# A change to a kernel

A Trainium2 kernel in Tile for eight cores. Each change is traced through the code before it is run; then its result is given, and at the end why.

## The inputs

From the reference program:

~~~python
D_MODEL = 1024
BATCH = 1
SEQ = 512
DEPTH = 2
CHUNK = 64
D_FF = 2816
SSD_WIDTH = D_MODEL // 2
SSD_HEAD_DIM = 64
SSD_HEADS = SSD_WIDTH // SSD_HEAD_DIM
SSD_GROUPS = 2
SSD_STATE = 64
SSD_CONV = 4
SSD_CONV_DIM = SSD_WIDTH + 2 * SSD_GROUPS * SSD_STATE
HG_WIDTH = D_MODEL - SSD_WIDTH
HG_HEADS = 8
HG_VAL_HEAD = HG_WIDTH // HG_HEADS
HG_KEY_HEAD = 64
HG_KEY_DIM = HG_HEADS * HG_KEY_HEAD
HG_CHUNK = 16
D_MIX = SSD_WIDTH + HG_WIDTH
D_PROJ = SSD_WIDTH + SSD_CONV_DIM + SSD_HEADS + 2 * HG_KEY_DIM + 2 * HG_WIDTH
NORM_EPS = 1e-6
kernel_name = "hymba_ssd_hgrn2_macaron_trunk"
_drawn_inputs = setup_float32
def setup_float32(seed: int = 0) -> dict:
    key = jax.random.key(0)
    ks = jax.random.split(key, 24)
    f32 = jnp.float32
    def nrm(k, shape, fan_in):
        return jax.random.normal(k, shape, f32) * (fan_in ** -0.5)
    def gain(k, shape):
        return 1.0 + 0.05 * jax.random.normal(k, shape, f32)
    u = jax.random.uniform(ks[11], (DEPTH, SSD_HEADS), f32)
    dt0 = jnp.exp(u * (jnp.log(0.1) - jnp.log(0.001)) + jnp.log(0.001))
    dt_bias = dt0 + jnp.log(-jnp.expm1(-dt0))
    return {
        "x": jax.random.normal(ks[0], (BATCH, SEQ, D_MODEL), f32),
        "ffn1_norm": gain(ks[1], (DEPTH, D_MODEL)),
        "ffn1_w_gate": nrm(ks[2], (DEPTH, D_MODEL, D_FF), D_MODEL),
        "ffn1_w_up": nrm(ks[3], (DEPTH, D_MODEL, D_FF), D_MODEL),
        "ffn1_w_down": nrm(ks[4], (DEPTH, D_FF, D_MODEL), D_FF),
        "mix_norm": gain(ks[5], (DEPTH, D_MODEL)),
        "w_in": nrm(ks[6], (DEPTH, D_MODEL, D_PROJ), D_MODEL),
        "ssd_conv_w": nrm(ks[7], (DEPTH, SSD_CONV, SSD_CONV_DIM), SSD_CONV),
        "ssd_conv_b": 0.02 * jax.random.normal(ks[8], (DEPTH, SSD_CONV_DIM), f32),
        "ssd_dt_bias": dt_bias,
        "ssd_a_log": jnp.log(jax.random.uniform(ks[9], (DEPTH, SSD_HEADS), f32, 1.0, 16.0)),
        "ssd_d": gain(ks[10], (DEPTH, SSD_HEADS)),
        "ssd_norm_w": gain(ks[12], (DEPTH, SSD_WIDTH)),
        "hg_lb_logits": 0.5 * jax.random.normal(ks[13], (DEPTH, HG_KEY_DIM), f32),
        "hg_norm_w": gain(ks[14], (DEPTH, HG_VAL_HEAD)),
        "w_out": nrm(ks[15], (DEPTH, D_MIX, D_MODEL), D_MIX),
        "ffn2_norm": gain(ks[16], (DEPTH, D_MODEL)),
        "ffn2_w_gate": nrm(ks[17], (DEPTH, D_MODEL, D_FF), D_MODEL),
        "ffn2_w_up": nrm(ks[18], (DEPTH, D_MODEL, D_FF), D_MODEL),
        "ffn2_w_down": nrm(ks[19], (DEPTH, D_FF, D_MODEL), D_FF),
        "final_norm": gain(ks[20], (D_MODEL,)),
    }
def setup_float32(seed=0):
    import zlib
    import numpy as np
    out = dict(_drawn_inputs(seed))
    spreads = {}
    factors = {'ssd_conv_b': 2.851}
    for name, (base, spread) in spreads.items():
        noise = np.random.default_rng([zlib.crc32(name.encode()), seed]).standard_normal(out[name].shape)
        drawn = base * np.exp(spread * noise) if base else spread * noise
        out[name] = __import__('jax').numpy.asarray(drawn.astype(out[name].dtype))
    for name, factor in factors.items():
        out[name] = (out[name] * factor).astype(out[name].dtype)
    return out
def setup_inputs():
    return {k: jnp.asarray(v).astype(jnp.bfloat16) for k, v in setup_float32(0).items()}
~~~

## The kernel

This version passes the check below. Parts that the changes do not touch are left out, as marked.

~~~python
import numpy as np
import ml_dtypes
import concourse.bass as bass
from concourse import mybir
BF = mybir.dt.bfloat16
F32 = mybir.dt.float32
ACTF = mybir.ActivationFunctionType
ALU = mybir.AluOpType
EPS = 1e-6
SHARD = ("core_a", "core_b", "hbm")
NH = 2
HT = 512 // NH
TS = HT // 8
NB = HT // 128
FT = [(0, 128), (128, 128), (256, 96)]
# ... lines 16 to 27 left out
def _consts():
# ... lines 29 to 31 left out
    c[:, C_TRI:C_TRI + 128] = i[:, None] <= i[None, :]
    c[:, C_STR:C_STR + 128] = i[:, None] > i[None, :]
    c[:, C_NEG:C_NEG + 128] = -29952.0 * (i[:, None] > i[None, :])
    c[:, C_M16:C_M16 + 128] = (i[:, None] <= i[None, :]) & (i[:, None] // 16 == i[None, :] // 16)
    c[:64, C_NORM:C_NORM + 64] = 1.0 / 64
    c[64:, C_NORM:C_NORM + 64] = 1.0 / 256
# ... lines 38 to 52 stand in the diff
    V, A, P, SP, G = nc.vector, nc.scalar, nc.tensor, nc.sync, nc.gpsimd
    act = A.activation
    mm = P.matmul
    pid = nc.partition_id()
    grp = pid // 4
    groups = [list(range(8))]
    with tc.sbuf_pool(name="w", bufs=1) as wp, tc.sbuf_pool(name="k", bufs=2) as kp, \
            tc.psum_pool(name="ps", bufs=1) as pp:
        cst = wp.tile([128, C_N], BF, name="cst")
        rows = wp.tile([56, 128], BF, name="rows")
        rowb = wp.tile([R_N, 128], BF, name="rowb")
        xrow = wp.tile([64, 1024], BF, name="xrow")
        scb = wp.tile([128, 3, 2], BF, name="scb")
        identt = wp.tile([128, 128], BF, name="identt")
        ones1kt = wp.tile([128, 128], BF, name="ones1kt")
        onest = wp.tile([128, 64], BF, name="onest")
        onesf = wp.tile([128, 128], F32, name="onesf")
        epsc = wp.tile([128, 1], F32, name="epsc")
        ident, ones1k = identt[:], ones1kt[:]
        A.preload_act_table_set("natural_log_exp_and_others")
        cdram = nc.inline_tensor(_consts(), name="cst_tab")
        for h in range(NH):
            SP.dma_start(out=xrow[h * TS:(h + 1) * TS, :], in_=ins["x"][0, bass.ds(pid * TS + h * HT, TS), :])
        for n, nm in enumerate(("ffn1_norm", "mix_norm", "ffn2_norm")):
            A.dma_start(out=rows[n * 16:n * 16 + 16, :], in_=ins[nm][:, :].rearrange("l (k p) -> (l k) p", p=128))
        A.dma_start(out=rows[48:56, :], in_=ins["final_norm"][:].rearrange("(k p) -> k p", p=128))
        G.memset(identt[:], 0.0)
        G.affine_select(out=identt[:], in_=identt[:], compare_op=ALU.not_equal, fill=1.0, base=0,
                        pattern=[[-1, 128]], channel_multiplier=1)
        V.memset(ones1kt[:], 1.0 / 1024)
        V.memset(epsc[:], EPS)
        V.memset(onesf[:], 1.0)
        V.memset(onest[:], 1.0)
        brow = wp.tile([1, 2, 2, 128], BF, name="brow")
        oner = wp.tile([1, HT], BF, name="oner")
        V.memset(brow[:], 0.0)
# ... lines 89 to 102 stand in the diff
            d = wp.tile([128, 3, 1024], BF, name=f"wd{l}{n}")
            wg = [ins[f"ffn{n}_w_{nm}"][l].rearrange("(k p) f -> p k f", p=128) for nm in ("gate", "up")]
            for j in range(2):
                for k in range(0, 8, 4):
                    load(g[:, k:k + 4, j * 352:j * 352 + 352], wg[j][:, k:k + 4, :])
            wd = ins[f"ffn{n}_w_down"]
# ... lines 109 to 112 left out
        def load_mix(l):
            m = wp.tile([128, 8, 513], BF, name=f"wm{l}")
# ... lines 115 to 117 left out
            for dst, src in cols:
                load(m[:, :, dst:dst + 64], w[:, :, bass.ds(src, 64)])
            load(m[:, :, 512:513], w[:, :, bass.ds(pid + 1280, 1)])
            Wm[l] = m
        def load_out(l):
            o = wp.tile([128, 8, 1024], BF, name=f"wo{l}", tag="wo")
            wo = ins["w_out"]
            for i, p0 in enumerate((64, 0)):
# ... lines 126 to 130 left out
        flush(4)
        SP.dma_start(out=cst[:], in_=cdram[:, :])
        SP.dma_start(out=rowb[:], in_=cdram[0:R_N, C_ROWB:C_ROWB + 128])
# ... lines 134 to 136 left out
        SP.dma_start(out=rowb[R_TA:R_TA + 8, 0:64], in_=cwr(sB))
        SP.dma_start(out=rowb[R_TA:R_TA + 8, 64:128], in_=cwr(sX))
        SP.dma_start(out=rowb[R_TB:R_TB + 8, 0:64], in_=cwr(sC))
        SP.dma_start(out=rowb[R_LB:R_LB + 2, 64:128], in_=ins["hg_lb_logits"][:, bass.ds(pid * 64, 64)])
        SP.dma_start(out=rowb[R_YN:R_YN + 16, 64:128], in_=ins["ssd_norm_w"][:, :].rearrange("l (c p) -> (l c) p", p=64))
        for l in range(2):
            SP.dma_start(out=rowb[R_YN + 8 * l:R_YN + 8 * l + 8, 0:64], in_=ins["hg_norm_w"][l:l + 1, :].to_broadcast([8, 64]))
        SP.dma_start(out=brow[0:1, :, 0, 0:64], in_=cb[:, sB].unsqueeze(0))
        SP.dma_start(out=brow[0:1, :, 0, 64:128], in_=cb[:, sX].unsqueeze(0))
        SP.dma_start(out=brow[0:1, :, 1, 0:64], in_=cb[:, sC].unsqueeze(0))
        for n, nm in enumerate(("ssd_a_log", "ssd_dt_bias", "ssd_d")):
            for l in range(2):
                SP.dma_start(out=scb[:, n, l:l + 1], in_=ins[nm][l:l + 1, bass.ds(pid, 1)].to_broadcast([128, 1]))
# ... lines 150 to 152 left out
        load_ffn(1, 1)
        load_mix(1)
        half = cst[:, C_HALF:C_HALF + 128]
        tri = cst[:, C_TRI:C_TRI + 128]
        strict = cst[:, C_STR:C_STR + 128]
# ... lines 158 to 164 stand in the diff
            return pp.tile(shape, dt, name=name, tag="S", bufs=2)
        hrecv = [wp.tile([128, 8, 8, TS], BF, name=f"hrecv{h}") for h in range(NH)]
        precv = [wp.tile([128, 8, 8, TS], BF, name=f"precv{h}") for h in range(NH)]
        yrecv = [wp.tile([128, 8, TS], BF, name=f"yrecv{h}") for h in range(NH)]
# ... lines 169 to 187 stand in the diff
                P.transpose(xp[:, k, :], xrow[:, k * 128:(k + 1) * 128], ident[0:64, 0:64])
            for h in range(NH):
                V.tensor_copy(xT[h][:], xp[:, :, h * TS:(h + 1) * TS])
            tabp = psS([128, 56], "tabp", BF)
            tab = wp.tile([128, 56], F32, name="tab")
            P.transpose(tabp[:], rows[:], ident[0:56, 0:56])
            V.tensor_copy(tab[:], tabp[:])
            def rsqrt_ms(dst, src, n0, n1):
                act(dst, src, ACTF.Ln, bias=epsc[n0:n1, 0:1])
                act(dst, dst, ACTF.Exp, scale=-0.5)
            def sigm(e, src, neg=True):
# ... lines 199 to 211 stand in the diff
                rs = kp.tile([128, TS], F32, name="rs")
                rsqrt_ms(rs[:], st[:], 0, 128)
                hs = kp.tile([128, 8, TS], BF, name="hs")
# ... lines 215 to 223 stand in the diff
                                    tile_position=(0, 32 * q))
                V.tensor_copy(fo[:], fp[:, 0, :])
                exch(frecv[h][:], fo[:], repeat="R p f -> S p R f")
# ... lines 227 to 235 stand in the diff
            acol = wp.tile([128, 2], F32, name="acol")
            diagD = wp.tile([128, 2, 64], BF, name="diagD")
            lbw = wp.tile([128, 8], F32, name="lbw")
            w = lambda i, n=1: lbw[64:128, i:i + n]
            lbc, lnoml = w(4), w(6)
            def setup_pe():
                tbp = psS([128, R_N], "tbp", BF)
                P.transpose(tbp[:], rowb[:], ident[0:R_N, 0:R_N])
                V.tensor_copy(tb[:], tbp[:])
                for l in range(2):
                    for j in range(2):
                        for k in range(4):
                            c = (R_TA, R_TB)[j] + 4 * l + k
                            V.tensor_scalar(diag[:, l, j, k, :], ident, tb[:, c:c + 1], None, ALU.mult)
            def setup_act():
                V.tensor_copy(scf[:], scb[:])
                act(acol[:], scf[:, 0, :], ACTF.Exp)
                V.tensor_scalar(acol[:], acol[:], -1.0, None, ALU.mult)
                V.memset(diagD[:], 0.0)
                for l in range(2):
                    V.tensor_scalar(diagD[64:128, l, :], ident[64:128, 64:128], scf[64:128, 2, l:l + 1], None, ALU.mult)
                L0, L1 = tb[64:128, R_LB:R_LB + 1], tb[64:128, R_LB + 1:R_LB + 2]
                V.tensor_tensor(w(0), L0, L1, ALU.max)
                V.tensor_tensor(w(1), L0, w(0), ALU.subtract)
                V.tensor_tensor(w(2), L1, w(0), ALU.subtract)
                act(w(1, 2), w(1, 2), ACTF.Exp)
                V.tensor_tensor(w(3), w(1), w(2), ALU.add)
                V.reciprocal(w(3), w(3))
                V.tensor_tensor(w(4), w(2), w(3), ALU.mult)
                V.tensor_tensor(w(5), w(1), w(3), ALU.mult)
                act(w(6), w(5), ACTF.Ln)
            def ffn(l, n, h):
# ... lines 268 to 287 stand in the diff
                    if q not in dn:
                        dn[q] = psA("dn", tag="F")
                    for j in range(2):
                        dc = 2 * q + j
                        for fi in fis:
                            M = FT[fi][1]
                            mm(dn[q][:, j, :], lhsT=d[0:M, fi, dc * 128:dc * 128 + 128], rhs=a[0:M, fi, :],
                               start=(fi == 0 and j == 0), stop=(fi == 2 and j == 1))
                def evac(q):
                    for j in range(2):
                        dst = snd[:, :, 2 * q + j, :]
                        src = dn[q][:, j, :].rearrange("p (s t) -> p s t", s=8)
                        if j == 0:
# ... lines 301 to 514 stand in the diff
                       rhs=ysq[64:128].rearrange("p (g j) t -> p g j t", g=2)[:, :, j, :], start=(j == 0), stop=(j == 3))
                yw = kp.tile([128, 8, TS], BF, name="yw")
                c = R_YN + 8 * l
                V.tensor_tensor(yw[:], yr[:], tb[:, c:c + 8].unsqueeze(2).to_broadcast([128, 8, TS]), ALU.mult)
                yrs = kp.tile([128, 2, TS], F32, name="yrs")
                rsqrt_ms(yrs[64:128], yst[64:128], 64, 128)
# ... lines 521 to 537 stand in the diff
                    yield from ffn_tail(h, 2 + l)
                    yield from mix(l, h)
# ... lines 540 to 547 stand in the diff
~~~

## The check

Each version is built for the chip and then run in the instruction-level simulator with its race detector on. The run must end, and the outputs must be finite and agree with the reference within bounds. A version can fail by a data race, a semaphore race, a deadlock, NaN or inf, wrong values, a read of memory that it has not written, or a refusal by the build. The simulator fills memory that was never written with NaN and refuses most reads of bytes that still belong to an earlier tile. Tile gives a tile its slot at its first write; tiles of one tag take their slots in the order in which the code first writes them, while other ready work may be reordered; a deadlock over slots is found when the kernel is built.

## Change 1, to the kernel above

~~~diff
--- before.py
+++ after.py
@@ -38,15 +38,6 @@
     c[:, C_CHK:C_CHK + 8] = i[:, None] // 16 == np.arange(8)[None, :]
     c[[R_TB + 3, R_TB + 7], C_ROWB + 64:C_ROWB + 128] = 1.0
     return c.astype(ml_dtypes.bfloat16)
-SEG = {"F": 12.0, "T": 4.0, "M": 24.0, "N": 4.0, "U": 5.0}
-def _script():
-    ev = []
-    for h in range(NH):
-        t = 10.0 * h
-        for n, seg in enumerate("FTMNUFT" * 2):
-            t0, t = t, t + SEG[seg]
-            ev.append((t0 if seg == "M" else t, h, n))
-    return [h for _, h, _ in sorted(ev)]
 def kernel(tc, ins, outs):
     nc = tc.nc
     out = outs[0]
@@ -89,14 +80,14 @@
         V.memset(oner[:], 1.0)
         Wgu, Wd, Wm, Wo = {}, {}, {}, {}
         todo = []
+        pace = wp.tile([1, 4], BF, name="pace")
         def load(dst, src):
             todo.append((dst, src))
         def flush(n, gate=None):
             for _ in range(min(n, len(todo))):
                 dst, src = todo.pop(0)
                 if gate is not None:
-                    corner = dst[0:1, 0, 0:1] if len(dst.shape) == 3 else dst[0:1, 0:1]
-                    G.tensor_copy(corner, gate)
+                    SP.dma_start(out=pace[:], in_=gate)
                 SP.dma_start(out=dst, in_=src)
         def load_ffn(l, n):
             g = wp.tile([128, 8, 704], BF, name=f"wgu{l}{n}")
@@ -158,7 +149,7 @@
         negm = cst[:, C_NEG:C_NEG + 128]
         m16 = cst[:, C_M16:C_M16 + 128].bitcast(mybir.dt.uint16)
         chk = cst[:, C_CHK:C_CHK + 8]
-        PB = {"F": 3, "M": 2}
+        PB = {"F": 2, "M": 2, "B": 1}
         def psA(name, dt=F32, tag="M"):
             return pp.tile([128, 2, 256], dt, name=name, tag=tag, bufs=PB[tag])
         def psS(shape, name, dt=F32):
@@ -169,19 +160,22 @@
         frecv = [wp.tile([128, 8, 256], BF, name=f"frecv{h}") for h in range(NH)]
         xT = [wp.tile([128, 8, TS], F32, name=f"xT{h}") for h in range(NH)]
         raw = [wp.tile([128, 2, 3 + 512], BF, name=f"raw{l}") for l in range(2)]
-        SM = [wp.tile([128, 128], BF, name=f"sm{i}") for i in range(2)]
+        SM = [wp.tile([128, NB, 128], BF, name=f"sm{i}") for i in range(NH)]
         for t in raw:
             G.memset(t[:, :, 0:3], 0.0)
         for t in SM:
             G.memset(t[:], 0.0)
+        import contextlib
+        stk = contextlib.ExitStack()
+        stk.enter_context(tc.manual_schedule())
         shared = [t[:] for t in hrecv + precv + yrecv + frecv]
         with tc.collective(replica_groups=groups, shared_outs=shared, sems=2 + 4 * 3 * NH) as cc:
             nsem = [0]
-            def exch(dst, src, ns=2300, **kw):
+            def exch(dst, src, **kw):
                 s = cc.sems[nsem[0]]
                 nsem[0] += 1
                 inc = cc.remote_dma_broadcast_einops(dst, src, remote_sem=s, **kw)
-                cc.wait_inc(s, inc, acquire=[dst], expected_ns=ns)
+                cc.wait_inc(s, inc, acquire=[dst])
             xps = psA("xps", BF)
             xp = xps[:].rearrange("p a b -> p (a b)").rearrange("p (k t) -> p k t", k=8)
             for k in range(8):
@@ -199,13 +193,12 @@
                 act(e, src, ACTF.Exp, scale=-1.0)
                 V.tensor_scalar(e, e, 1e18, None, ALU.min)
                 act(e, e, ACTF.Ln, bias=1.0)
-            def norm1(h, widx):
+            def norm(h, widx, last=False):
                 sq = kp.tile([128, 8, TS], BF, name="sq")
                 act(sq[:], xT[h][:], ACTF.Square)
                 xw = kp.tile([128, 8, TS], F32, name="xw")
-                V.tensor_tensor(xw[:], xT[h][:], tab[:, widx * 8:widx * 8 + 8].unsqueeze(2).to_broadcast([128, 8, TS]), ALU.mult)
-                return sq, xw
-            def norm2(h, sq, xw, last=False):
+                G.tensor_tensor(xw[:], xT[h][:], tab[:, widx * 8:widx * 8 + 8].unsqueeze(2).to_broadcast([128, 8, TS]), ALU.mult)
+                yield 0, 1000
                 st = psS([128, TS], "st")
                 for k in range(8):
                     mm(st[:], lhsT=ones1k, rhs=sq[:, k, :], start=(k == 0), stop=(k == 7))
@@ -215,9 +208,11 @@
                 V.tensor_tensor(hs[:], xw[:], rs[:].unsqueeze(1).to_broadcast([128, 8, TS]), ALU.mult)
                 if not last:
                     exch(hrecv[h][:], hs[:], repeat="R p k t -> S p R k t")
+                    yield 220, 3500
                     return
+                yield 220, 1000
                 fo = kp.tile([128, 256], BF, name="fo")
-                fp = psA("fp", BF, "F")
+                fp = psS([128, 1, 256], "fp", BF)
                 for q in range(4):
                     for j in range(2):
                         P.transpose(fp[32 * q:32 * q + 32, 0, j * 128:j * 128 + 128], hs[:, 2 * q + j, :], ident,
@@ -227,9 +222,13 @@
                 for q in range(4):
                     SP.dma_start(out=out[0, h * HT:(h + 1) * HT, q * 256:q * 256 + 256].rearrange("(r p) f -> p r f", p=TS),
                                  in_=frecv[h][32 * q:32 * q + 32])
-            for h in range(NH):
-                norm2(h, *norm1(h, 0))
-                flush(3 if h == 0 else 9, xT[h][0:1, 0, 0:1])
+                yield 200, 0
+            for _ in norm(0, 0):
+                pass
+            flush(3)
+            for _ in norm(1, 0):
+                pass
+            flush(2)
             tb = wp.tile([128, R_N], F32, name="tb")
             diag = wp.tile([128, 2, 2, 4, 128], BF, name="diag")
             scf = wp.tile([128, 3, 2], F32, name="scf")
@@ -268,20 +267,33 @@
                 g, d = Wgu[l, n], Wd[l, n]
                 hr = hrecv[h]
                 a = kp.tile([128, 3, HT], BF, name="a")
+                npace = 2 if (l, n, h) == (0, 1, 0) else 1
+                def glu(fi, ps):
+                    M = FT[fi][1]
+                    e = kp.tile([128, HT], F32, name="e")
+                    act(e[0:M], ps[0:M, 0, :], ACTF.Exp, scale=-1.0)
+                    up = kp.tile([128, HT], BF, name="up")
+                    act(up[0:M], ps[0:M, 1, :], ACTF.Copy)
+                    gs = kp.tile([128, HT], F32, name="gs")
+                    V.tensor_scalar(e[0:M], e[0:M], 1e18, None, ALU.min)
+                    V.tensor_tensor(gs[0:M], up[0:M], ps[0:M, 0, :], ALU.mult)
+                    act(e[0:M], e[0:M], ACTF.Ln, bias=1.0)
+                    act(e[0:M], e[0:M], ACTF.Exp, scale=-1.0)
+                    V.tensor_tensor(a[0:M, fi, :], gs[0:M], e[0:M], ALU.mult)
+                    flush(npace, a[0:1, fi, 0:4])
+                prev = None
                 for fi, (f0, M) in enumerate(FT):
                     ps = psA("gu", tag="F")
                     for j in range(2):
                         for k in range(8):
                             mm(ps[0:M, j, :], lhsT=g[:, k, j * 352 + f0:j * 352 + f0 + M], rhs=hr[:, :, k, :],
                                start=(k == 0), stop=(k == 7))
-                    e = kp.tile([128, HT], F32, name="e")
-                    sigm(e[0:M], ps[0:M, 0, :])
-                    s = kp.tile([128, HT], BF, name="s")
-                    act(s[0:M], e[0:M], ACTF.Exp, scale=-1.0)
-                    gs = kp.tile([128, HT], F32, name="gs")
-                    V.tensor_tensor(gs[0:M], s[0:M], ps[0:M, 0, :], ALU.mult)
-                    V.tensor_tensor(a[0:M, fi, :], gs[0:M], ps[0:M, 1, :], ALU.mult)
-                    flush(1, a[0:1, fi, 0:1])
+                        if j == 0 and fi > 0:
+                            glu(fi - 1, prev)
+                        if j == 1 and fi == 2:
+                            glu(fi, ps)
+                        yield 860, 0
+                    prev = ps
                 snd = kp.tile([128, 8, 8, TS], BF, name="snd")
                 dn = {}
                 def down(q, fis):
@@ -301,214 +313,260 @@
                             V.tensor_copy(dst, src)
                         else:
                             act(dst, src, ACTF.Copy)
-                for q in range(3):
-                    down(q, (0, 1))
-                for q in range(3):
-                    down(q, (2,))
-                    evac(q)
-                    flush(1, snd[0:1, 0, 2 * q + 1, 0:1])
+                    flush(npace, snd[0:1, 0, 2 * q + 1, 0:4])
+                down(0, (0, 1))
+                down(1, (0, 1))
+                yield 860, 900
+                down(0, (2,))
+                evac(0)
+                down(1, (2,))
+                evac(1)
+                yield 430, 0
+                down(2, (0, 1, 2))
+                evac(2)
+                yield 640, 0
                 down(3, (0, 1, 2))
                 evac(3)
                 exch(precv[h][:], snd[:], rearrange="R p S k t -> S p R k t")
-                yield
+                yield 640, 2900
             def ffn_tail(h, widx, last=False):
-                ps = pp.tile([128, 8, TS], F32, name="red", tag="S", bufs=2)
+                ps = psS([128, 8, TS], "red")
                 for r in range(8):
                     mm(ps[:], lhsT=half, rhs=precv[h][:, r, :, :], start=(r == 0), stop=(r == 7))
                 V.tensor_tensor(xT[h][:], xT[h][:], ps[:], ALU.add)
-                sq, xw = norm1(h, widx)
-                norm2(h, sq, xw, last)
-                yield
+                yield 860, 0
+                yield from norm(h, widx, last)
             SS32 = [wp.tile([64, 64], F32, name=f"ss32_{l}") for l in range(2)]
             HS32 = [wp.tile([128, 64], F32, name=f"hs32_{l}") for l in range(2)]
             def mix(l, h):
                 m, hr = Wm[l], hrecv[h]
-                def proj(ps, c0):
-                    for j in range(2):
-                        for k in range(8):
-                            mm(ps[:, j, :], lhsT=m[:, k, c0 + j * 128:c0 + j * 128 + 128], rhs=hr[:, :, k, :],
-                               start=(k == 0), stop=(k == 7))
+                W = lambda nm, dt=F32, fr=HT: kp.tile([128, fr], dt, name=nm, bufs=1)
+                if (l, h) == (0, 0):
+                    setup_act()
+                def proj(ps, j, c0):
+                    for k in range(8):
+                        mm(ps[:, j, :], lhsT=m[:, k, c0 + j * 128:c0 + j * 128 + 128], rhs=hr[:, :, k, :],
+                           start=(k == 0), stop=(k == 7))
+                psb = psA("pb", tag="B")
+                eb = kp.tile([128, 2, HT], F32, name="eb", bufs=1)
+                ef, egq = eb[64:128, 0, :], eb[:, 1, :]
+                f = psb[64:128, 0, :]
+                KV = W("KV", BF)
+                proj(psb, 0, 256)
+                act(ef, f, ACTF.Exp, scale=-1.0)
+                V.tensor_scalar(ef, ef, 1e18, None, ALU.min)
+                yield 860, 0
+                proj(psb, 1, 256)
+                l1T = W("l1T"); l1 = l1T[64:128]
+                act(l1, ef, ACTF.Ln, bias=1.0)
+                if l == 1:
+                    l2T = W("l2T"); l2 = l2T[64:128]
+                    act(l2, ef, ACTF.Ln, bias=1.0, scale=lbc)
+                act(egq, psb[:, 1, :], ACTF.Exp, scale=-1.0)
+                tT = W("tT"); t = tT[64:128]
+                V.tensor_tensor(t, l1, f, ALU.add)
+                yield 860, 0
+                psa = psA("pa")
                 rw = raw[l]
-                psa = psA("pa")
-                proj(psa, 0)
                 r0 = 3 + HT * h
-                V.tensor_copy(rw[:, 0, r0:r0 + HT], psa[:, 0, :])
+                proj(psa, 0, 0)
+                V.tensor_scalar(egq, egq, 1e18, None, ALU.min)
+                act(KV[0:64, :], psb[0:64, 0, :], ACTF.Copy)
+                BT = W("BT"); B = BT[64:128]
+                for b in range(NB):
+                    s_ = slice(b * 128, b * 128 + 128)
+                    if l == 0:
+                        V.tensor_tensor_scan(B[:, s_], onesf[64:128, :], l1[:, s_], 0.0, ALU.mult, ALU.subtract)
+                    else:
+                        V.tensor_tensor_scan(B[:, s_], l2[:, s_], l1[:, s_], 0.0, ALU.add, ALU.subtract)
+                act(egq, egq, ACTF.Ln, bias=1.0)
+                act(rw[:, 0, r0:r0 + HT], psa[:, 0, :], ACTF.Copy)
+                yield 860, 0
+                proj(psa, 1, 0)
                 act(rw[:, 1, r0:r0 + HT], psa[:, 1, :], ACTF.Copy)
-                psb = psA("pb")
-                proj(psb, 256)
-                KV = kp.tile([128, HT], BF, name="KV")
-                V.tensor_copy(KV[0:64, :], psb[0:64, 0, :])
-                eb = kp.tile([128, 2, HT], F32, name="eb", bufs=1)
-                sigm(eb[:], psb[:])
-                sgb = kp.tile([128, HT], F32, name="sgb", bufs=1)
-                act(sgb[:], eb[:, 1, :], ACTF.Exp, scale=-1.0)
-                sgq = kp.tile([128, HT], BF, name="sgq")
-                V.tensor_tensor(sgq[:], sgb[:], psb[:, 1, :], ALU.mult)
+                act(egq, egq, ACTF.Exp, scale=-1.0)
+                Bc = B.rearrange("p (c i) -> p c i", i=16)
+                B4 = B.rearrange("p (b c i) -> p b c i", c=8, i=16)
+                bmT = W("bmT"); bm = bmT[64:128]
+                V.tensor_tensor(bm.rearrange("p (c i) -> p c i", i=16), Bc,
+                                Bc[:, :, 7:8].to_broadcast([64, HT // 16, 16]), ALU.subtract)
+                RT = kp.tile([128, NB, 8], F32, name="RT"); R = RT[64:128]
+                V.tensor_tensor(R[:, :, 0:7], B4[:, :, 1:8, 7], B4[:, :, 0:7, 7], ALU.subtract)
+                V.tensor_tensor(R[:, :, 7], B4[:, :, 7, 15], B4[:, :, 7, 7], ALU.subtract)
+                V.tensor_tensor(t, t, bm, ALU.add)
+                yield 860, 0
                 psr = psS([1, HT], "psr")
                 for k in range(8):
                     mm(psr[:], lhsT=m[:, k, 512:513], rhs=hr[:, :, k, :], start=(k == 0), stop=(k == 7))
                 dtr = kp.tile([1, HT], F32, name="dtr")
+                keT = W("keT", BF); ke = keT[64:128]
+                act(ke, t, ACTF.Exp, scale=-1.0, **({"bias": lnoml} if l == 1 else {}))
+                act(R, R, ACTF.Exp)
                 act(dtr[:], psr[:], ACTF.Copy)
+                V.tensor_tensor(KV[64:128, :].rearrange("p (c i) -> p c i", i=16),
+                                ke.rearrange("p (c i) -> p c i", i=16),
+                                R.rearrange("p b c -> p (b c)").unsqueeze(2).to_broadcast([64, HT // 16, 16]), ALU.mult)
+                RR = kp.tile([128, NB, 64, 8], F32, name="RR", bufs=1)
+                G.tensor_copy(RR[64:128], R.unsqueeze(2).to_broadcast([64, NB, 64, 8]))
+                G.memset(RR[64:128, :, :, 0:1], 0.0)
+                yield 860, 0
                 psc = psA("pc")
-                sab = kp.tile([128, 2, HT], BF, name="sab")
                 for j in range(2):
                     mm(psc[:, j, :], lhsT=brow[0:1, l, j, :], rhs=oner[:], start=True, stop=False)
                     for k in range(4):
                         mm(psc[:, j, :], lhsT=diag[:, l, j, k, :], rhs=rw[:, j, r0 - 3 + k:r0 - 3 + k + HT],
                            start=False, stop=(k == 3))
                 ec = kp.tile([128, 2, HT], F32, name="ec", bufs=1)
-                sigm(ec[:], psc[:])
-                act(ec[:], ec[:], ACTF.Exp, scale=-1.0)
-                V.tensor_tensor(sab[:], ec[:], psc[:], ALU.mult)
+                e1T = W("e1T"); e1 = e1T[64:128]
+                act(e1, bm, ACTF.Exp)
+                act(ec[:], psc[:], ACTF.Exp, scale=-1.0)
+                sgq = W("sgq", BF)
+                V.tensor_tensor(sgq[:], egq, psb[:, 1, :], ALU.mult)
+                q = sgq[64:128]
+                qeT = W("qeT", BF); qe = qeT[64:128]
+                V.tensor_tensor(qe, e1, q, ALU.mult)
                 psd = psS([128, NB], "psd")
                 for b in range(NB):
                     mm(psd[:, b:b + 1], lhsT=dtr[0:1, b * 128:b * 128 + 128], rhs=onesf[0:1, 0:1], start=True, stop=True)
-                if l == 0 and h == 0:
-                    setup_act()
-                f = psb[64:128, 0, :]
-                W = lambda nm, dt=F32, fr=HT: kp.tile([128, fr], dt, name=nm, bufs=(1 if dt == F32 else 2))
-                l1 = eb[64:128, 0, :]
-                if l == 1:
-                    exT, l2T = W("exT"), W("l2T")
-                    l2 = l2T[64:128]
-                    act(exT[64:128], f, ACTF.Exp, scale=-1.0)
-                    V.tensor_scalar(exT[64:128], exT[64:128], 1e18, None, ALU.min)
-                    act(l2, exT[64:128], ACTF.Ln, bias=1.0, scale=lbc)
                 dts = kp.tile([128, 8, NB], F32, name="dts")
                 D = lambda i: dts[:, i, :]
                 V.tensor_scalar(D(0), psd[:], scf[:, 1, l:l + 1], None, ALU.add)
+                yield 1200, 0
+                tpk = psS([128, NB, 128], "tpk", BF)
+                for b in range(NB):
+                    P.transpose(tpk[:, b, :], KV[:, b * 128:b * 128 + 128], ident)
+                vk = kp.tile([128, NB, 128], BF, name="vk", bufs=1)
+                act(vk[:], tpk[:], ACTF.Copy)
                 V.scalar_tensor_tensor(D(1), D(0), -1.0, D(0), ALU.mult, ALU.min)
                 act(D(2), D(1), ACTF.Exp)
                 act(D(2), D(2), ACTF.Ln, bias=1.0)
+                V.tensor_scalar(ec[:], ec[:], 1e18, None, ALU.min)
+                Ve = kp.tile([128, NB, 64, 8], BF, name="Ve", bufs=1)
+                for b in range(NB):
+                    (V if b == 0 else G).tensor_tensor(Ve[:, b], vk[:, b, 0:64].unsqueeze(2).to_broadcast([128, 64, 8]),
+                                                       chk.unsqueeze(1).to_broadcast([128, 64, 8]), ALU.mult)
+                act(ec[:], ec[:], ACTF.Ln, bias=1.0)
+                scp = psS([128, NB, 128], "scp")
+                for b in range(NB):
+                    s_ = slice(b * 128, b * 128 + 128)
+                    mm(scp[:, b, :], lhsT=ke[:, s_], rhs=qe[:, s_], start=True, stop=True)
+                sm = SM[h]
+                V.copy_predicated(sm[:], m16.unsqueeze(1).to_broadcast([128, NB, 128]), scp[:])
+                yield 250, 900
                 V.scalar_tensor_tensor(D(3), D(0), 0.0, D(2), ALU.max, ALU.add)
                 V.tensor_scalar(D(4), D(3), acol[:, l:l + 1], None, ALU.mult)
                 hib = kp.tile([128, NB], BF, name="hib")
                 V.tensor_copy(hib[:], D(4))
                 V.tensor_tensor(D(5), D(4), hib[:], ALU.subtract)
-                tT = W("tT"); t = tT[64:128]
-                V.tensor_tensor(t, l1, f, ALU.add)
-                BT = W("BT"); B = BT[64:128]
-                for b in range(NB):
-                    s_ = slice(b * 128, b * 128 + 128)
-                    if l == 0:
-                        V.tensor_tensor_scan(B[:, s_], onesf[64:128, :], l1[:, s_], 0.0, ALU.mult, ALU.subtract)
-                    else:
-                        V.tensor_tensor_scan(B[:, s_], l2[:, s_], l1[:, s_], 0.0, ALU.add, ALU.subtract)
-                Bc = B.rearrange("p (c i) -> p c i", i=16)
-                B4 = B.rearrange("p (b c i) -> p b c i", c=8, i=16)
-                bmT = W("bmT"); bm = bmT[64:128]
-                V.tensor_tensor(bm.rearrange("p (c i) -> p c i", i=16), Bc,
-                                Bc[:, :, 7:8].to_broadcast([64, HT // 16, 16]), ALU.subtract)
-                V.tensor_tensor(t, t, bm, ALU.add)
-                keT = W("keT", BF); ke = keT[64:128]
-                act(ke, t, ACTF.Exp, scale=-1.0, **({"bias": lnoml} if l == 1 else {}))
-                e1T = W("e1T"); e1 = e1T[64:128]
-                act(e1, bm, ACTF.Exp)
+                act(ec[:], ec[:], ACTF.Exp, scale=-1.0)
+                U = [psA("U0", tag="B"), psA("U1")]
+                U = [u[:].rearrange("p a b -> p (a b)") for u in U]
+                ST = kp.tile([128, NB, 64, 8], BF, name="ST", bufs=1)
+                def scan(b):
+                    mm(U[b][64:128, :], lhsT=vk[:, b, 64:128], rhs=Ve[:, b], start=True, stop=True)
+                    V.tensor_tensor_scan(ST[64:128, b].rearrange("p v c -> p (v c)"), RR[64:128, b].rearrange("p v c -> p (v c)"),
+                                         U[b][64:128, :], 0.0, ALU.mult, ALU.add)
+                scan(0)
+                Tt = kp.tile([128, 2, NB, 128], BF, name="Tt", bufs=1)
+                for b in range(NB):
+                    V.tensor_scalar(Tt[:, 0, b, :], tri, D(4)[:, b:b + 1], None, ALU.mult)
+                    V.tensor_scalar(Tt[:, 1, b, :], tri, D(5)[:, b:b + 1], None, ALU.mult)
+                sab = kp.tile([128, 2, HT], BF, name="sab")
+                V.tensor_tensor(sab[:], ec[:], psc[:], ALU.mult)
                 eBT = W("eBT"); eB = eBT[64:128]
                 act(eB, B, ACTF.Exp)
-                RT = kp.tile([128, NB, 8], F32, name="RT"); R = RT[64:128]
-                V.tensor_tensor(R[:, :, 0:7], B4[:, :, 1:8, 7], B4[:, :, 0:7, 7], ALU.subtract)
-                V.tensor_tensor(R[:, :, 7], B4[:, :, 7, 15], B4[:, :, 7, 7], ALU.subtract)
-                act(R, R, ACTF.Exp)
-                RR = kp.tile([128, NB, 64, 8], F32, name="RR", bufs=1)
-                act(RR[64:128], R.unsqueeze(2).to_broadcast([64, NB, 64, 8]), ACTF.Copy)
-                G.memset(RR[64:128, :, :, 0:1], 0.0)
-                q = sgq[64:128]
-                qeT = W("qeT", BF); qe = qeT[64:128]
-                V.tensor_tensor(qe, e1, q, ALU.mult)
+                yield 220, 1500
+                sd = psA("sd")
+                T2 = lambda i: Tt[:, i].rearrange("p b t -> p (b t)")
+                mm(sd[:, 0, :], lhsT=strict, rhs=T2(0), start=True, stop=False)
+                mm(sd[:, 0, :], lhsT=strict, rhs=T2(1), start=False, stop=False)
+                mm(sd[:, 0, :], lhsT=ident, rhs=negm.unsqueeze(1).to_broadcast([128, NB, 128]), start=False, stop=True)
+                mm(sd[0:64, 1, :], lhsT=onest[:], rhs=T2(0), start=True, stop=False)
+                mm(sd[0:64, 1, :], lhsT=onest[:], rhs=T2(1), start=False, stop=True)
+                Lm = kp.tile([128, NB, 128], F32, name="Lm", bufs=1)
+                act(Lm[:].rearrange("p b t -> p (b t)"), sd[:, 0, :], ACTF.Exp)
+                Ea = kp.tile([64, NB, 128], F32, name="Ea", bufs=1)
+                act(Ea[:].rearrange("p b t -> p (b t)"), sd[0:64, 1, :], ACTF.Exp)
                 qBT = W("qBT", BF); qB = qBT[64:128]
-                V.tensor_tensor(qB, eB, q, ALU.mult)
-                V.tensor_tensor(KV[64:128, :].rearrange("p (c i) -> p c i", i=16),
-                                ke.rearrange("p (c i) -> p c i", i=16),
-                                R.rearrange("p b c -> p (b c)").unsqueeze(2).to_broadcast([64, HT // 16, 16]), ALU.mult)
+                G.tensor_tensor(qB, eB, q, ALU.mult)
+                yield 550, 0
+                scan(1)
+                cbp = psS([128, NB, 128], "cbp")
+                for b in range(NB):
+                    s_ = slice(b * 128, b * 128 + 128)
+                    mm(cbp[:, b, :], lhsT=sab[0:64, 0, s_], rhs=sab[0:64, 1, s_], start=True, stop=True)
+                Gm = kp.tile([128, NB, 128], BF, name="Gm", bufs=1)
+                V.tensor_tensor(Gm[:], Lm[:], cbp[:], ALU.mult)
+                tps = psS([128, NB, 128], "tps", BF)
+                for b in range(NB):
+                    P.transpose(tps[:, b, :], sab[:, 0, b * 128:b * 128 + 128], ident)
+                Bx = kp.tile([128, NB, 128], BF, name="Bx", bufs=1)
+                V.tensor_tensor(Bx[:, :, 0:64], tps[:, :, 0:64], Lm[:, :, 127:128].to_broadcast([128, NB, 64]), ALU.mult)
+                V.tensor_tensor(Bx[:, :, 64:128], tps[:, :, 64:128], D(3).unsqueeze(2).to_broadcast([128, NB, 64]), ALU.mult)
+                CE = kp.tile([64, NB, 128], BF, name="CE", bufs=1)
+                G.tensor_tensor(CE[:].rearrange("p b t -> p (b t)"), Ea[:].rearrange("p b t -> p (b t)"), sab[0:64, 1, :], ALU.mult)
+                yield 500, 800
                 O = pp.tile([128, HT], F32, name="O", tag="O", bufs=1)
-                for b in range(NB):
+                Hn = HS32[l][64:128]
+                def inner_h(b):
                     first = (h == 0 and b == 0)
                     s_ = slice(b * 128, b * 128 + 128)
-                    Tt = kp.tile([128, 2, 128], BF, name="Tt")
-                    V.tensor_scalar(Tt[:, 0, :], tri, D(4)[:, b:b + 1], None, ALU.mult)
-                    V.tensor_scalar(Tt[:, 1, :], tri, D(5)[:, b:b + 1], None, ALU.mult)
-                    sd = psA("sd")[:].rearrange("p a b -> p (a b)").rearrange("p (a b) -> p a b", b=128)
-                    mm(sd[:, 0, :], lhsT=strict, rhs=Tt[:, 0, :], start=True, stop=False)
-                    mm(sd[:, 0, :], lhsT=strict, rhs=Tt[:, 1, :], start=False, stop=False)
-                    mm(sd[:, 0, :], lhsT=ident, rhs=negm, start=False, stop=True)
-                    mm(sd[0:64, 1, :], lhsT=onest[:], rhs=Tt[:, 0, :], start=True, stop=False)
-                    mm(sd[0:64, 1, :], lhsT=onest[:], rhs=Tt[:, 1, :], start=False, stop=True)
-                    mm(sd[:, 2, :], lhsT=sab[0:64, 0, s_], rhs=sab[0:64, 1, s_], start=True, stop=True)
-                    Lm = kp.tile([128, 128], F32, name="Lm")
-                    act(Lm[:], sd[:, 0, :], ACTF.Exp)
-                    Ea = kp.tile([64, 128], F32, name="Ea")
-                    act(Ea[:], sd[0:64, 1, :], ACTF.Exp)
-                    Gm = kp.tile([128, 128], BF, name="Gm")
-                    V.tensor_tensor(Gm[:], Lm[:], sd[:, 2, :], ALU.mult)
-                    CE = kp.tile([64, 128], BF, name="CE")
-                    V.tensor_tensor(CE[:], Ea[:], sab[0:64, 1, s_], ALU.mult)
-                    tp = psS([128, 2, 128], "tp", BF)
-                    P.transpose(tp[:, 0, :], sab[:, 0, s_], ident)
-                    P.transpose(tp[:, 1, :], KV[:, s_], ident)
-                    Bx = kp.tile([128, 128], BF, name="Bx")
-                    V.tensor_scalar(Bx[:, 0:64], tp[:, 0, 0:64], Lm[:, 127:128], None, ALU.mult)
-                    V.tensor_scalar(Bx[:, 64:128], tp[:, 0, 64:128], D(3)[:, b:b + 1], None, ALU.mult)
-                    vk = kp.tile([128, 128], BF, name="vk")
-                    act(vk[:], tp[:, 1, :], ACTF.Copy)
-                    Ve = kp.tile([128, 64, 8], BF, name="Ve")
-                    V.tensor_tensor(Ve[:], vk[:, 0:64].unsqueeze(2).to_broadcast([128, 64, 8]),
-                                    chk.unsqueeze(1).to_broadcast([128, 64, 8]), ALU.mult)
-                    U = psS([128, 512], "U")
-                    mm(U[64:128, :], lhsT=vk[:, 64:128], rhs=Ve[:], start=True, stop=True)
-                    scp = psS([128, 128], "scp")
-                    mm(scp[:], lhsT=ke[:, s_], rhs=qe[:, s_], start=True, stop=True)
-                    sm = SM[b]
-                    V.copy_predicated(sm[:], m16, scp[:])
-                    ST = kp.tile([128, 64, 8], BF, name="ST")
-                    V.tensor_tensor_scan(ST[64:128].rearrange("p v c -> p (v c)"), RR[64:128, b].rearrange("p v c -> p (v c)"),
-                                         U[64:128, :], 0.0, ALU.mult, ALU.add)
-                    Oy = O[64:128, s_]
-                    mm(Oy, lhsT=Bx[:, 64:128], rhs=Gm[:], start=True, stop=False)
-                    mm(Oy, lhsT=diagD[:, l, :], rhs=sab[:, 0, s_], start=False, stop=first)
-                    if not first:
-                        mm(Oy, lhsT=Sb[l][:], rhs=CE[:], start=False, stop=True)
-                    cp = psS([64, 64], "cp")
-                    mm(cp[:], lhsT=Bx[:, 0:64], rhs=Bx[:, 64:128], start=True, stop=True)
-                    if first:
-                        V.tensor_copy(SS32[l][:], cp[:])
-                    else:
-                        V.scalar_tensor_tensor(SS32[l][:], SS32[l][:], Ea[:, 127:128], cp[:], ALU.mult, ALU.add)
-                    Sb[l] = kp.tile([64, 64], BF, name="Sb")
-                    act(Sb[l][:], SS32[l][:], ACTF.Copy)
                     Oh = O[0:64, s_]
-                    mm(Oh, lhsT=vk[:, 0:64], rhs=sm[:], start=True, stop=False)
+                    mm(Oh, lhsT=vk[:, b, 0:64], rhs=sm[:, b, :], start=True, stop=False)
                     if not first:
                         mm(Oh, lhsT=Hb[l][64:128, :], rhs=qB[:, s_], start=False, stop=False)
                     for c in range(1, 8):
                         c_ = slice(b * 128 + c * 16, b * 128 + c * 16 + 16)
-                        mm(O[0:64, c_], lhsT=ST[64:128, :, c - 1], rhs=qe[:, c_], start=False, stop=(c == 7))
-                    Hn = HS32[l][64:128]
+                        mm(O[0:64, c_], lhsT=ST[64:128, b, :, c - 1], rhs=qe[:, c_], start=False, stop=(c == 7))
                     if first:
-                        V.tensor_copy(Hn, ST[64:128, :, 7])
+                        V.tensor_copy(Hn, ST[64:128, b, :, 7])
                     else:
-                        V.scalar_tensor_tensor(Hn, Hn, eB[:, b * 128 + 127:b * 128 + 128], ST[64:128, :, 7], ALU.mult, ALU.add)
+                        V.scalar_tensor_tensor(Hn, Hn, eB[:, b * 128 + 127:b * 128 + 128], ST[64:128, b, :, 7], ALU.mult, ALU.add)
                     Hb[l] = kp.tile([128, 64], BF, name="Hb")
                     act(Hb[l][64:128], Hn, ACTF.Copy)
-                yield
-                osq = kp.tile([64, HT], BF, name="osq")
+                def inner_s(b, cp):
+                    first = (h == 0 and b == 0)
+                    s_ = slice(b * 128, b * 128 + 128)
+                    Oy = O[64:128, s_]
+                    mm(Oy, lhsT=Bx[:, b, 64:128], rhs=Gm[:, b, :], start=True, stop=False)
+                    mm(Oy, lhsT=diagD[:, l, :], rhs=sab[:, 0, s_], start=False, stop=first)
+                    if not first:
+                        mm(Oy, lhsT=Sb[l][:], rhs=CE[:, b, :], start=False, stop=True)
+                    if first:
+                        V.tensor_copy(SS32[l][:], cp[:, b, :])
+                    else:
+                        V.scalar_tensor_tensor(SS32[l][:], SS32[l][:], Ea[:, b, 127:128], cp[:, b, :], ALU.mult, ALU.add)
+                    Sb[l] = kp.tile([64, 64], BF, name="Sb")
+                    act(Sb[l][:], SS32[l][:], ACTF.Copy)
+                inner_h(0)
+                cp = psS([64, NB, 64], "cp")
+                for b in range(NB):
+                    mm(cp[:, b, :], lhsT=Bx[:, b, 0:64], rhs=Bx[:, b, 64:128], start=True, stop=True)
+                inner_s(0, cp)
+                yield 700, 600
+                inner_h(1)
+                inner_s(1, cp)
+                yield 500, 0
+                osq = kp.tile([64, HT], BF, name="osq", bufs=1)
                 act(osq[:], O[0:64, :], ACTF.Square)
+                ys = kp.tile([128, HT], BF, name="ys")
+                V.tensor_tensor(ys[64:128, :], O[64:128, :], sab[64:128, 1, :], ALU.mult)
+                og = kp.tile([64, HT], F32, name="og", bufs=1)
+                V.tensor_tensor(og[:], O[0:64, :], sgq[0:64, :], ALU.mult)
+                yield 0, 500
                 hst = psS([64, HT], "hst")
                 mm(hst[:], lhsT=cst[0:64, C_NORM:C_NORM + 64], rhs=osq[:], start=True, stop=True)
                 hrs = kp.tile([64, HT], F32, name="hrs", bufs=1)
                 rsqrt_ms(hrs[:], hst[:], 0, 64)
-                ys = kp.tile([128, HT], BF, name="ys")
-                V.tensor_tensor(ys[64:128, :], O[64:128, :], sab[64:128, 1, :], ALU.mult)
-                og = kp.tile([64, HT], F32, name="og", bufs=1)
-                V.tensor_tensor(og[:], O[0:64, :], sgq[0:64, :], ALU.mult)
                 V.tensor_tensor(ys[0:64, :], og[:], hrs[:], ALU.mult)
-                exch(yrecv[h][:], ys[:].rearrange("p (s t) -> p s t", s=8), rearrange="R p S t -> S p R t", ns=1100)
-                yield
+                exch(yrecv[h][:], ys[:].rearrange("p (s t) -> p s t", s=8), rearrange="R p S t -> S p R t")
+                yield 107, 2700
             Sb, Hb = {}, {}
             def mix_tail(l, h, widx):
                 yr = yrecv[h]
                 ysq = kp.tile([128, 8, TS], BF, name="ysq")
                 act(ysq[64:128], yr[64:128], ACTF.Square)
+                yield 0, 400
                 yst = psS([128, 2, TS], "yst")
                 for j in range(4):
                     mm(yst[64:128], lhsT=cst[64:128, C_NORM:C_NORM + 64],
@@ -521,17 +579,17 @@
                 for g in range(2):
                     V.tensor_tensor(yw[64:128, 4 * g:4 * g + 4, :], yw[64:128, 4 * g:4 * g + 4, :],
                                     yrs[64:128, g, :].unsqueeze(1).to_broadcast([64, 4, TS]), ALU.mult)
-                ps = pp.tile([128, 8, TS], F32, name="red", tag="S", bufs=2)
+                yield 60, 1300
+                ps = psS([128, 8, TS], "red")
                 for dc in range(8):
                     for c in range(8):
                         mm(ps[:, dc, :], lhsT=Wo[l][:, c, dc * 128:dc * 128 + 128], rhs=yw[:, c, :], start=(c == 0), stop=(c == 7))
                 V.tensor_tensor(xT[h][:], xT[h][:], ps[:], ALU.add)
-                sq, xw = norm1(h, widx)
                 if l == 0 and h == NH - 1:
                     load_out(1)
                     load_ffn(1, 2)
-                norm2(h, sq, xw)
-                yield
+                yield 1300, 0
+                yield from norm(h, widx)
             def stream(h):
                 for l in range(2):
                     yield from ffn(l, 1, h)
@@ -540,8 +598,36 @@
                     yield from mix_tail(l, h, 4 + l)
                     yield from ffn(l, 2, h)
                     yield from ffn_tail(h, (1 if l == 0 else 6), last=(l == 1))
-            st = [stream(h) for h in range(NH)]
-            for n, h in enumerate(_script()):
-                next(st[h])
-                if n == 0:
+            def stage(h):
+                for l in range(2):
+                    for nm, gen in (("F", ffn(l, 1, h)), ("T", ffn_tail(h, 2 + l)), ("M", mix(l, h)),
+                                    ("U", mix_tail(l, h, 4 + l)), ("F", ffn(l, 2, h)),
+                                    ("T", ffn_tail(h, (1 if l == 0 else 6), last=(l == 1)))):
+                        yield nm, gen
+            stages = [stage(h) for h in range(NH)]
+            cur = [next(g) for g in stages]
+            ready, now, holder = [0.0, 0.0], 0.0, {}
+            begun = False
+            while any(c is not None for c in cur):
+                best = None
+                for h in range(NH):
+                    if cur[h] is None or holder.get(cur[h][0], h) != h:
+                        continue
+                    key = (max(ready[h], now), cur[h][0] == "F", h)
+                    if best is None or key < best:
+                        best = key
+                h = best[2]
+                nm, gen = cur[h]
+                if nm in "MF":
+                    holder[nm] = h
+                r = next(gen, None)
+                if r is None:
+                    holder.pop(nm, None)
+                    cur[h] = next(stages[h], None)
+                    continue
+                now = max(now, ready[h]) + r[0]
+                ready[h] = now + r[1]
+                if not begun:
                     setup_pe()
+                    begun = True
+        stk.close()
~~~

### Trace

1. Hunks in order.
   - `SEG`/`_script` removed: host-side order only.
   - `pace` [1,4] BF added; `flush` now gates with an SP DMA into `pace`.
   - `PB` becomes F 2, M 2, B 1.
   - `SM` becomes [128,NB,128], one per stream. `manual_schedule` is entered; `exch` loses `ns`.
   - `norm1`/`norm2` merge into the generator `norm`, with `xw` on G and `fp` in tag S.
   - Prologue flushes become 3 and 2.
   - `ffn`: `glu` lags one tile; `down`/`evac` are split by yields.
   - `mix`: reordered, batched over b, most scratch at bufs=1, U0 in tag B.
   - Tails gain yields. A greedy host loop with `holder` replaces the script.

2. PSUM total. [128,2,256] F32 is 2048 bytes, one bank. F 2 + M 2 + B 1 + S 2 + O 1 = 8 banks, and the old 3+2+2+1 was also 8. It fits exactly.

3. Tag F, two slots. gu0 takes s0 and gu1 takes s1. gu2 needs s0, whose readers are in `glu(0)`, issued at fi=1, j=0. dn0 needs s1, freed by `glu(1)` at fi=2, j=0. dn1 needs s0, freed by `glu(2)` at fi=2, j=1. dn2 follows `evac(0)` and dn3 follows `evac(1)`. Can the other stream's `ffn` cut in? `holder.get(cur[h][0], h) != h` keeps it out. No slot cycle here.

4. Accumulation bits. `dn` uses `start=(fi == 0 and j == 0)`: the whole bank's bits clear once, then j=1 overwrites where clear, as the Trainium skill's PSUM page describes. Splitting into (0,1) then (2) adds no other start in that bank. In `O`, `inner_h(0)` finishes its columns before `inner_h(1)` starts and clears bits in quadrants 0-1; data stay. `inner_s` uses quadrants 2-3 and likewise runs b=0 to its end first. `sd[0:64, 1, :]` starts after the `sd[:, 0, :]` group has ended. Sound.

5. Tags M and B. M order per mix is pa, pc, sd, U1. sd takes pa's slot, last read by `act(rw[:, 1, ...])`. U1 takes pc's slot, last read by the `sab` multiply, which precedes sd. U0 takes psb's slot; psb's last reader is `V.tensor_tensor(sgq[:], egq, psb[:, 1, :], ...)`, issued before `scan(0)`. Mixes exclude each other through the M holder, so the bufs=1 scratch has its readers issued before reuse.

6. Tag S, two slots, shared by both streams. Which S tile stays open over a yield? st, psr, psd, tpk, scp, cbp, tps, yst and red are all read inside their segment. `cp` is not: `inner_s(1, cp)` reads it after `yield 700, 600`. The other stream may then write st, red, yst or fp, one open at a time. The one free slot serves each in turn, since slots come from a free pool. Only strict rotation would make the second such tile wait on `cp`'s later read. The language description says free pool, so this does not close into a cycle; it is the tightest spot.

7. `kp` tiles over yields. `sq`, `xw`, `hs` have two slots and two streams, one live each. `Hb`/`Sb` have two slots: each new one is written after the old one's readers are issued. The mixes go in the order (0,0), (0,1), (1,0), (1,1). Stream 0 needs U, F, T, F, T before mix(1,0), while non-F work is preferred on ties, so stream 1's mix(0,1) comes first.

8. Scheduler. Can both streams be barred? A stream holds only its current tag, so the holder can always run. After `yield 640, 2900` in `ffn`, stream 1 wanting F is barred, stream 0 is picked, `next` returns None and the holder is popped without advancing `now`. It goes on.

9. Weight loads under program order: is each weight written before its first read? Lines 109-112, 126-130 and 150-152 are left out. The old prologue flushed 4+3+9=16, matching 4 gate/up loads, 3 down loads, 9 for `load_mix(0)`. Now 4+3+2 precede ffn(0,1,0), covering its own weights. Its 3 `glu` and 4 `evac` calls at `npace=2` flush 14, making 16 past the down loads, against 9 needed by mix(0,0). ffn(0,1,1) adds 7, giving 23 before ffn(0,2,0), which needs 16 plus the unseen w_out count x. Later ffn calls add up to 7 each while loads are queued: mix(1,0) needs 32+x against at least 37, probably 44; ffn(1,2,0) needs 39+2x, all that is queued, against calls for about 51. A w_out split of a few loads fits. `load_out(1)` is queued after mix_tail(0,1)'s matmuls, so the reused `wo` slot has its readers issued first.

10. `pace`. Sources `a[0:1, fi, 0:4]` and `snd[0:1, 0, 2 * q + 1, 0:4]` are [1,4] BF, written just above. Repeated writes of `pace` are ordered by Tile. SP waits only on earlier work.

11. Semaphores. 2 prologue exchanges plus 6 per layer and stream: 2+24=26, equal to `2 + 4 * 3 * NH`. Each is used once. Remote overwrite of `hrecv[h]`: the writer first holds every core's `precv` or `yrecv` data, which depend on all reads of `hrecv`, `psr` included through D(3), Bx and ys. `precv` and `yrecv` reads feed xT and so the next `hrecv`. Ordered.

12. Operands. G gets only SBUF: xT/tab, vk/chk, R, eB/q, Ea/sab. V gets at most one PSUM tensor each: `up` is copied to SBUF before multiplying `ps[0:M, 0, :]`; Bx takes tps with Lm or D(3). `negm` broadcast as a moving operand is a zero step, 256 columns.

13. Values in mix. l1 = ln(1+ef), with ef clamped first; t = l1+f+bm; R is exponentiated before KV and RR; `RR[..., 0:1]` is zeroed after the copy, on G. The scan restarts per block with 0.0. `SM[h]` keeps its zeros outside m16. `setup_act` runs at mix(0,0), after `setup_pe` (after the first segment) wrote tb. The arithmetic matches the old one.

14. SBUF: doubling by NB mostly meets bufs going from 2 to 1; the growth is small.

15. Weighing. No certain fault was found. The riskiest new access is `cp` held over a yield with tag S shared, closed by the free-pool slot and one-at-a-time use elsewhere; next come the flush counts, which rest partly on unseen lines. The forecast is a pass, with a slot deadlock as the main alternative.

Verdict before the run: it passes the check (chance of passing: 72 in 100).

### Result

The version passed the check.

## Why change 1 passed

A near version deadlocked:

~~~text
concourse.bass_interp.DeadlockException: Deadlock detected!
Tile gu_389 (needed by I-390, InstMatmult from kernel.py::289) is waiting for a slot of tag 'F' of pool 'ps' (bufs=2); all of that tag's slots are held by dn_378, dn_383.
If the tiles on a line above must be live at the same time, raise bufs= for their tag or give some of them another tag.
Core 0, ins I-391, InstMatmult from kernel.py::289 deadlocked waiting for instruction I-390, InstMatmult from kernel.py::289 to start in instruction I-391
Core 0, ins I-392, InstMatmult from kernel.py::289 deadlocked waiting for instruction I-391, InstMatmult from kernel.py::289 to start in instruction I-392
[cut]
~~~

From that version to this one:

~~~diff
--- before.py
+++ after.py
@@ -607,10 +607,10 @@
             stages = [stage(h) for h in range(NH)]
             cur = [next(g) for g in stages]
-            ready, now, holder = [0.0, 0.0], 0.0, None
+            ready, now, holder = [0.0, 0.0], 0.0, {}
             begun = False
             while any(c is not None for c in cur):
                 best = None
                 for h in range(NH):
-                    if cur[h] is None or (cur[h][0] == "M" and holder not in (None, h)):
+                    if cur[h] is None or holder.get(cur[h][0], h) != h:
                         continue
                     key = (max(ready[h], now), cur[h][0] == "F", h)
@@ -619,10 +619,9 @@
                 h = best[2]
                 nm, gen = cur[h]
-                if nm == "M":
-                    holder = h
+                if nm in "MF":
+                    holder[nm] = h
                 r = next(gen, None)
                 if r is None:
-                    if nm == "M":
-                        holder = None
+                    holder.pop(nm, None)
                     cur[h] = next(stages[h], None)
                     continue
~~~

The likeliest break is tag `F`, which now has two slots. Inside `ffn`, `down(0, (0, 1))` and `down(1, (0, 1))` fill both slots with open sums. `yield 860, 900` then returns to the host loop before `down(0, (2,))`, `evac(0)` and their pair have been issued. If the other stream issued its first `gu` matmul there, that matmul would stand ahead of the finishing ones on TensorE and wait for a slot that only they free. `manual_schedule` keeps TensorE's instructions in program order.

The near version did this. Its test guarded only `"M"`, so two `ffn` generators could interleave, and the build reported `gu_389` waiting while `dn_378, dn_383` held all slots. That these are one stream's `dn[0]` and `dn[1]` at that yield follows from the code: it is the only yield in `ffn` at which a `dn` tile's `evac` is not yet issued.

Here `holder.get(cur[h][0], h) != h` with `if nm in "MF"` bars the second stream from stage `F` until `holder.pop(nm, None)` runs. A stream holds at most its current stage's entry in `holder`, so the loop can always pick the holder again. The rule that decides comes from the code and the message. The near version's fault is found while building, so nothing of it reaches a chip.

The trace in hindsight. The forecast was right. Step 3 decided it: it asked whether the other stream's `ffn` can cut in and closed that with the holder line, which is what the near run bears out. Step 8 closed the matching risk of mutual blocking. No step that the verdict rests on proves false; the word "growth" in step 14 does, as said below.

Step 15 ranked `cp` as the riskiest access; the near run shows tag `F` to be the proven one. The pass settles that `cp` held over `yield 700, 600` makes no slot cycle in this order, and that the space fits.

Step 9 rests on left-out lines: the three down loads, the nine of `load_mix` and the size of w_out are inferred. The pass settles that no weight was read before it was written. Step 14 formed no total, and its "growth" is false: `KV`, `sgq`, `keT`, `qeT`, `qBT` and `osq` go from two buffers to one and `sgb` and `exT` are gone, which outweighs the new `l1T` and the larger `SM`, so the SBUF use falls.

To carry over, for generators that share a PSUM tag and are interleaved in a fixed order: list the tiles still open at each yield and check that no other stream can need more slots of that tag at once than those tiles leave free before the instructions that free them are issued.
